# A change to a kernel

A Trainium2 kernel in Tile. Each change is traced through the code before it is run; then its result is given, and at the end why.

## The inputs

From the reference program:

~~~python
D_MODEL = 1024
BATCH = 1
SEQ = 512
DEPTH = 1
D_MIX = D_MODEL
D_ATTN = D_MIX // 2
D_LRU = D_MIX - D_ATTN
HEAD_DIM = 64
V_DIM = 2 * HEAD_DIM
N_ATTN_HEADS = D_ATTN // V_DIM
N_LRU_BLOCKS = 8
LRU_BLOCK = D_LRU // N_LRU_BLOCKS
CONV_WIDTH = 4
CONV_PAD = (CONV_WIDTH // 2, CONV_WIDTH - 1 - CONV_WIDTH // 2)
LRU_C = 8.0
MIX_IN = 3 * D_ATTN + 2 * D_LRU
D_FF = ((8 * D_MODEL // 3 + 127) // 128) * 128
ROPE_THETA = 10000.0
Q_BLOCK = 128
EPS = 1e-6
N_SUB = 3
_first_inputs = first_inputs
_narrow_inputs = first_inputs
DEPTH_2 = 2
GRID_W = 64
CTX_LEN = 256
N_Q_HEADS = 8
N_KV_HEADS = 2
Q_PER_KV = N_Q_HEADS // N_KV_HEADS
ATTN_WIDTH = N_Q_HEADS * HEAD_DIM
KV_WIDTH = N_KV_HEADS * HEAD_DIM
POOL_WINDOWS = (2, 4, 8, 16)
POOL_GROUP = 128
POOL_WIDTH = POOL_GROUP * len(POOL_WINDOWS)
SG_GROUPS = 4
SG_GROUP_WIDTH = 128
SG_CHUNK = 128
SG_WIDTH = SG_GROUPS * SG_GROUP_WIDTH
CONV_WIDTH_2 = 512
CONV_K = 3
EVEN_IN = ATTN_WIDTH + 2 * KV_WIDTH + POOL_WIDTH
TOP_K = 2
def setup_inputs(seed=0):
    out = dict(first_inputs(seed))
    for name, value in second_inputs(seed + 1).items():
        if name != "x":
            out[name + "_2"] = value
    return out
def setup_inputs(seed=0):
    import zlib
    import numpy as np
    out = dict(_drawn_inputs(seed))
    spreads = {}
    factors = {'ctx_2': 5.707,
     'q_gain_2': 8.0,
     'k_gain_2': 8.0,
     'sg_gain_2': 4.797,
     'router_g_b_2': 23.122,
     'router_e_b_2': 24.818,
     'sg_b_2': 3.463}
    for name, (base, spread) in spreads.items():
        noise = np.random.default_rng([zlib.crc32(name.encode()), seed]).standard_normal(out[name].shape)
        drawn = base * np.exp(spread * noise) if base else spread * noise
        out[name] = __import__('jax').numpy.asarray(drawn.astype(out[name].dtype))
    for name, factor in factors.items():
        out[name] = (out[name] * factor).astype(out[name].dtype)
    return out
~~~

## The kernel

This version passes the check below. Parts that the changes do not touch are left out, as marked.

~~~python
from contextlib import ExitStack
import numpy as np
import concourse.bass as bass
import concourse.tile as tile
from concourse import mybir
F32 = mybir.dt.float32
F32R = mybir.dt.float32r
BF16 = mybir.dt.bfloat16
FP16 = mybir.dt.float16
I32 = mybir.dt.int32
AF = mybir.ActivationFunctionType
OP = mybir.AluOpType
AX = mybir.AxisListType
PSUM = bass.MemoryType.PSUM
ET = mybir.EngineType
P = 128
D = 1024
S = 512
KD = D // P
EPS = 1e-6
DFF = 2816
NF = DFF // P
FF_PARTS = (7, 6, 6, 3)
NE = 16
NX = 3
NBLK = 23
NROW = 2 * S
NOROW = 2048.0
NWROW = NE * 6 * P
LAMBDA_INIT = 0.8 - 0.6 * float(np.exp(-0.3 * 0))
VEC = {}
_o = 0
for _n, _w in (
    ("b_ada", 72), ("norm_g", 48), ("mod_b", 96), ("n1g", 16), ("n2g", 16), ("conv_w", 16), ("conv_b", 4),
    ("lru_b", 16), ("lru_lam", 8), ("subln", 1), ("q_gain", 1), ("k_gain", 1), ("pool_scale", 4),
    ("conv2_w", 12), ("rbias", 2), ("invf", 1),
):
    VEC[_n] = (_o, _w)
    _o += _w
NVEC = _o
MAT = {n: i for i, n in enumerate(("ident", "perm1", "perm2", "bd64", "ones1024", "ones128"))}
MC = {}
_o = 0
for _n, _w in (("iota", 128), ("prio", 4), ("one16", 16), ("tok", 8), ("wrow", 6)):
    MC[_n] = _o
    _o += _w
NMC = _o
def halves():
    return (slice(0, 256), slice(256, 512))
class Prog:
    def __init__(self, tc, A, ctx, nk4=27, nhf=5, nraw=3, nw=10, nmv=3):
        self.tc, self.nc, self.A = tc, tc.nc, A
        self.n = 0
        self.cp = ctx.enter_context(tc.tile_pool(name="cp", bufs=1))
        self.k4p = ctx.enter_context(tc.tile_pool(name="k4", bufs=nk4))
        self.rawp = ctx.enter_context(tc.tile_pool(name="raw", bufs=nraw))
        self.wp = ctx.enter_context(tc.tile_pool(name="w", bufs=nw))
        self.mvp = ctx.enter_context(tc.tile_pool(name="mv", bufs=nmv))
        self.hfp = ctx.enter_context(tc.tile_pool(name="hf", bufs=nhf))
        self.smp = ctx.enter_context(tc.tile_pool(name="sm", bufs=2))
        self.psp = ctx.enter_context(tc.tile_pool(name="ps", bufs=1, space=PSUM))
        self.dr = ctx.enter_context(tc.tile_pool(name="dr", bufs=1, space=bass.MemoryType.DRAM))
        self.bgq = []
        self.fixed = None
    def nm(self, s):
        self.n += 1
        return f"{s}_{self.n}"
    def k4(self, dt=F32, s="k4"):
        if self.fixed is not None:
            n = self.roles[s] = self.roles.get(s, -1) + 1
            if (s, n) not in self.fixed:
                self.fixed[s, n] = self.k4p.tile([P, 1024], dt, name=self.nm(s), tag="k4")
            return self.fixed[s, n]
        return self.k4p.tile([P, 1024], dt, name=self.nm(s), tag="k4")
    def raw(self):
        return self.rawp.tile([P, 1024], F32, name=self.nm("raw"), tag="raw")
    def w(self):
        return self.wp.tile([P, 1024], F32R, name=self.nm("w"), tag="w")
    def aux(self, dt=F32, s="aux"):
        return self.mvp.tile([P, 1024], dt, name=self.nm(s), tag="mv")
    def hf(self, dt=F32, s="hf"):
        return self.hfp.tile([P, 256], dt, name=self.nm(s), tag="hf")
    def sq(self):
        return self.hfp.tile([P, 256], F32, name=self.nm("sq"), tag="sq", bufs=3)
    def acc(self):
        return self.hfp.tile([P, 256], F32, name=self.nm("acc"), tag="acc", bufs=2)
    def pg(self, dt=F32, s="pg"):
        return self.hfp.tile([P, 512], dt, name=self.nm(s), tag="pg", bufs=5)
    def sm(self, w, dt=F32, tag=None, bufs=2, p=P):
        return self.smp.tile([p, w], dt, name=self.nm("sm"), tag=tag or f"s{w}", bufs=bufs)
    def cst(self, w, dt=F32, s="c"):
        n = self.nm(s)
        return self.cp.tile([P, w], dt, name=n, tag=n)
    def psa(self, dt=F32):
        return self.psp.tile([P, 512], dt, name=self.nm("pa"), tag="pa", bufs=3)
    def pst(self):
        return self.psp.tile([P, 512], F32, name=self.nm("pt"), tag="pt", bufs=1)
    def psb(self, dt=F32):
        return self.psp.tile([P, 1024], dt, name=self.nm("pb"), tag="pb", bufs=2)
    def vec(self, name, i=0, n=1):
        o = VEC[name][0] + i
        return self.vecs[:, o:o + n]
    def mat(self, name):
        i = MAT[name]
        return self.mats[:, i * P:(i + 1) * P]
    def soon(self, n=400):
        return self.tc.high_priority(offset=n)
    def hilo(self, src, hi, lo):
        self.nc.scalar.copy(hi, src)
        self.nc.vector.tensor_sub(lo, src, hi.bitcast(F32))
    def mm3(self, p, wh, wl, xh, xl, start, stop):
        mm = self.nc.tensor.matmul
        mm(p, wh, xh, start=start, stop=False)
        mm(p, wh, xl, start=False, stop=False)
        mm(p, wl, xh, start=False, stop=stop)
    def wload(self, src, a, w, where="ww"):
        raw = self.raw()
        hi, lo = ({"w": self.w, "k": lambda: self.k4(F32R, "wk"), "a": lambda: self.aux(F32R)}[c]() for c in where)
        n = a * w
        dst = raw[:, :n]
        if a > 1:
            dst = dst.rearrange("p (a w) -> p a w", a=a)
        self.nc.sync.dma_start(dst, src)
        self.hilo(raw[:, :n], hi[:, :n], lo[:, :n])
        return hi, lo
    def wchunk(self, arr, i, where="ww"):
        return self.wload(arr[i], 1, arr.shape[-1], where)
    def setup(self):
        nc, A = self.nc, self.A
        self.x = []
        xt = [self.k4(F32, "x") for _ in range(4)]
        srep = self.k4(F32, "srep")
        nc.sync.dma_start(srep, A["c_rep"][0])
        self.s1 = srep
        nc.scalar.activation(srep, srep, AF.Silu)
        self.vecs = self.cst(NVEC)
        nc.sync.dma_start(self.vecs, A["vecs"])
        self.mats = self.cst(len(MAT) * P)
        nc.sync.dma_start(self.mats, A["mats"])
        for i in range(4):
            nc.sync.dma_start(xt[i], A["xT"][i])
        self.set_x(xt)
        self.xs = self.dr.tile([4, P, 1024], F32, name="xs", tag="xs")
        self.eps = self.cst(1)
        nc.vector.memset(self.eps, EPS)
    def set_x(self, tiles):
        self.xt = tiles
        self.x = [t[:, j * 512:(j + 1) * 512] for t in tiles for j in range(2)]
    def spill_x(self):
        for i, t in enumerate(self.xt):
            self.nc.sync.dma_start(self.xs[i], t)
        self.xt = self.x = None
    def load_x(self):
        tiles = [self.k4(F32, "x") for _ in range(4)]
        for i, t in enumerate(tiles):
            self.nc.sync.dma_start(t, self.xs[i])
        self.set_x(tiles)
    def mv_group(self, arr, g, outs, now=False):
        def step(m):
            def go():
                if now:
                    w = self.k4(F32, "mv")
                else:
                    w = self.aux()
                self.nc.sync.dma_start(w, arr[g * 8 + m])
                for i, (s, dst) in enumerate(outs):
                    last = i == len(outs) - 1
                    junk = w if last else self.k4(F32, "junk")
                    self.nc.vector.scalar_tensor_tensor(
                        junk, w, 1.0, s, op0=OP.mult, op1=OP.mult, accum_out=dst[:, m:m + 1])
# ... lines 171 to 176 left out
    def bg(self, n):
        for _ in range(min(n, len(self.bgq))):
            self.bgq.pop(0)()
    def bg_flush(self):
        self.bg(len(self.bgq))
    def queue(self, fn):
        self.bgq.append(fn)
    def gvec(self, s="gv"):
        return self.cst(8, F32, s)
    def rstd_into(self, out, t, m, ps, n):
        nc = self.nc
        nc.scalar.activation(out, ps, AF.Abs_reciprocal_sqrt, bias=self.eps[:, 0:1], scale=1.0)
        nc.vector.tensor_scalar(m, ps, EPS, -0.5, op0=OP.add, op1=OP.mult)
        nc.vector.tensor_mul(t, out, out)
        nc.vector.tensor_mul(t, t, m)
        nc.vector.scalar_tensor_tensor(out, t, 1.5, out, op0=OP.add, op1=OP.mult)
    def rstd_half(self, acc):
        p = self.pst()
        self.nc.tensor.matmul(p[:, :256], self.mat("ones1024"), acc, start=True, stop=True)
        r, t, m = self.hf(), self.hf(), self.hf()
        self.rstd_into(r, t, m, p[:, :256], 256)
        return r
    def sq_add(self, src, acc, first):
        nc = self.nc
        if first:
            nc.scalar.square(acc, src)
        else:
            s = self.sq()
            nc.scalar.square(s, src)
            nc.gpsimd.tensor_add(acc, acc, s)
    def prenorm(self, hs, acc, G, sh, h, x=None):
        nc = self.nc
        x = x or self.x
        r = self.rstd_half(acc)
        for k in range(KD):
            t = self.hf()
            nc.vector.tensor_mul(t, x[k][:, hs], r)
            if isinstance(h[k], tuple):
                hi, lo = h[k]
                nc.scalar.activation(t, t, AF.Identity, bias=sh[:, k:k + 1], scale=G[:, k:k + 1])
                self.hilo(t, hi[:, hs], lo[:, hs])
            else:
                nc.vector.tensor_scalar(h[k][:, hs], t, G[:, k:k + 1], sh[:, k:k + 1], op0=OP.mult, op1=OP.add)
    def postnorm(self, hs, acc, y, Gp):
        nc = self.nc
        r = self.rstd_half(acc)
        acc2 = self.acc()
        for m in range(KD):
            t = self.hf()
            nc.vector.tensor_mul(t, y[m][:, hs], r)
            xm = self.x[m][:, hs]
            nc.vector.scalar_tensor_tensor(xm, t, Gp[:, m:m + 1], xm, op0=OP.mult, op1=OP.add)
            self.sq_add(xm, acc2, m == 0)
        return acc2
    def alloc_split(self, n=KD):
        out = []
        for i in range(0, n, 2):
            a, b = self.k4(F32R, "hh"), self.k4(F32R, "hl")
            for j in range(2):
                if i + j < n:
                    out.append((a[:, j * 512:(j + 1) * 512], b[:, j * 512:(j + 1) * 512]))
        return out
    def alloc_f32(self, n=KD):
        out = []
        for i in range(0, n, 2):
            a = self.k4(F32, "pg")
            out += [a[:, 0:512], a[:, 512:1024]][:n - i]
        return out
    def ffn(self, h, win, wout, boundary, split=2, bg=0):
# ... lines 246 to 248 left out
        for part, nf in enumerate(FF_PARTS):
# ... lines 250 to 252 left out
            def gate_up(pair, at, cols, n):
# ... lines 254 to 261 left out
                with self.soon():
                    sv = self.pg()[:, :n]
                    nc.scalar.activation(sv, pg[:, :n], AF.Silu)
                    nc.vector.tensor_mul(sv, sv, pu[:, :n])
                    self.hilo(sv, ah, al)
            last = part == len(FF_PARTS) - 1
            first = fs if last else fs[:split] if part == 0 else []
            pairs = []
            if last:
                self.bg_flush()
            for i, f in enumerate(first):
                pairs.append((self.wchunk(win, 2 * f), self.wchunk(win, 2 * f + 1, "kk" if i > 1 else "ww")))
            act = [self.k4(F32R, "act") for f in first]
            if last:
                dn = [self.wchunk(wout[part], i, "ka") for i in range(nf)]
                for hs in halves():
                    for pr, at in zip(pairs, act):
                        gate_up(pr, at, hs, 256)
                    acc = self.acc()
# ... lines 281 to 292 left out
                continue
            for hs in halves() if first else ():
                for pr, at in zip(pairs, act):
                    gate_up(pr, at, hs, 256)
            self.bg(bg * len(first))
            for f in fs[len(first):]:
                at = self.k4(F32R, "act")
                act.append(at)
                gate_up((self.wchunk(win, 2 * f), self.wchunk(win, 2 * f + 1)), at, slice(0, 512), 512)
                self.bg(bg)
            if y is None:
                y = self.alloc_f32()
            for m in range(KD):
# ... lines 306 to 310 left out
                if part == 0:
                    nc.scalar.copy(y[m], py)
                else:
                    nc.vector.tensor_add(y[m], y[m], py)
    def proj_steps(self, p, w, h, cols=slice(0, 512)):
        wh, wl = w
        for k in range(KD):
            ks = slice(k * P, (k + 1) * P)
            self.mm3(p, wh[:, ks], wl[:, ks], h[k][0][:, cols], h[k][1][:, cols], k == 0, k == KD - 1)
            if k % 2 == 1:
                yield 1.3
    def proj(self, *a):
        for _ in self.proj_steps(*a):
            pass
    @staticmethod
    def weave(*streams):
        live = [[0.0, t, g] for g, t in streams]
        while live:
            s = min(live, key=lambda v: v[0] / v[1])
            try:
                s[0] += next(s[2])
            except StopIteration:
                live.remove(s)
    def halfwise(self, items, h, hs):
        for w, evac in items:
            p = self.psa()[:, :256]
            self.proj(p, w, h, hs)
            with self.soon():
                evac(hs, p)
    def tok_half(self, wt, h, hs):
        pp = self.psb()
        out = []
        for b in range(2):
            bs = slice(hs.start + b * P, hs.start + (b + 1) * P)
            p = pp[:, b * 512:b * 512 + 512]
            for k in range(KD):
                wh, wl = wt[k // 2]
                ws = slice((k % 2) * 512, (k % 2) * 512 + 512)
                self.mm3(p, h[k][0][:, bs], h[k][1][:, bs], wh[:, ws], wl[:, ws], k == 0, k == KD - 1)
            out.append(p)
        return out
    def out_proj(self, srcs, arr, evac, done):
        mix = self.alloc_split()
        for k in range(KD):
            self.hilo(srcs[k], mix[k][0], mix[k][1])
        self.load_x()
        wt = [self.wchunk(arr, m, "kk" if m > 4 else "ww") for m in range(KD)]
        for hs in halves():
            acc = self.acc()
            for m in range(KD):
                py = self.psa()[:, :256]
                self.proj(py, wt[m], mix, hs)
                evac(m, hs, py, acc)
            done(hs, acc, mix)
    def rope_tables(self):
        nc = self.nc
        cs = self.k4(F32, "cs")
        pos = self.k4(I32, "pos")
        nc.sync.dma_start(pos[:, :512], self.A["pos"])
        w = self.k4(F32, "ang")
        ang, kk = w[:, :512], w[:, 512:]
# ... lines 372 to 390 left out
        return cs
    def rope(self, src, perm, cos, sin, hi, lo):
        nc = self.nc
        n = src.shape[-1]
        pp = self.psa()[:, :n]
        nc.tensor.matmul(pp, self.mat(perm), src, start=True, stop=True)
        t, u = self.pg()[:, :n], self.pg()[:, :n]
        nc.gpsimd.tensor_mul(t, src, cos)
        nc.vector.tensor_mul(u, pp, sin)
        nc.vector.tensor_add(t, t, u)
        self.hilo(t, hi, lo)
# ... lines 402 to 437 left out
    def lru_chunk(self, c, A, wg, h, arr, iy, rec):
        nc = self.nc
        if A is None:
            A = self.k4(F32, "xc")
# ... lines 442 to 449 left out
        B = self.k4(F32R, "xcs")
        xh, xl = B[:, :512], B[:, 512:]
        self.hilo(xc, xh, xl)
        T = []
# ... lines 454 to 482 left out
        py = self.psa()
# ... lines 484 to 489 left out
        nc.vector.scalar_tensor_tensor(g, g, 1.0, py, op0=OP.add, op1=OP.mult)
# ... lines 491 to 507 left out
        wt = [(self.k4(F32R, "wth"), self.k4(F32R, "wtl")) for _ in range(1)]
# ... lines 509 to 527 left out
        def flip(n, pe):
            pt = self.psa()
            for c in range(4):
                nc.tensor.transpose(pt[:, c * P:(c + 1) * P], pe[:, c * P:(c + 1) * P], self.mat("ident"))
            dst = [t.rearrange("p (c q) -> p c q", c=4)[:, :, (n % 2) * P:(n % 2 + 1) * P] for t in wt[-1]]
            self.hilo(pt.rearrange("p (c q) -> p c q", c=4), dst[0], dst[1])
        def values(half):
            for c in range(4):
                e = slice(hd * P, hd * P + P)
                el = slice(512 + e.start, 512 + e.stop)
                ks = slice(c * 256, c * 256 + 256)
                self.mm3(po[:, half * 256:half * 256 + 256], v[c][:, e], v[c][:, el], wt[-1][0][:, ks], wt[-1][1][:, ks], c == 0, c == 3)
# ... lines 540 to 561 left out
    def mixer1(self, h, cs, evac, done):
        nc, A = self.nc, self.A
        arr = A["mix_in"]
        X = [self.k4(F32, "xc") for _ in range(2)]
# ... lines 566 to 581 left out
        wg = self.wchunk(A["lru_g"], 0)
# ... lines 583 to 588 left out
            def others():
                nonlocal wg, rec
                c = i + 1
                if c < 4:
                    yield from self.diff_qk(c, arr, h, cs, qk[c])
                    if c == 2:
                        wg = self.wchunk(A["lru_g"], 1)
                        rec += self.alloc_f32(2)
                    yield from self.lru_chunk(c, X[c] if c < 2 else None, wg, h, arr, 4 + c, rec[c])
            self.weave((self.diff_head(i, *qk[i], v, att[i]), 11.0), (others(), 25.0))
        self.out_proj(att + rec, A["mix_out"], evac, done)
    def head_norm(self, ps, gain, n):
        nc = self.nc
        sq = self.pg()[:, :n]
        nc.scalar.square(sq, ps)
        pm = self.psa()[:, :n]
        nc.tensor.matmul(pm, self.mat("bd64"), sq, start=True, stop=True)
        r, t = self.pg()[:, :n], self.pg()[:, :n]
        self.rstd_into(r, t, sq, pm, n)
        nc.vector.scalar_tensor_tensor(t, ps, gain, r, op0=OP.mult, op1=OP.mult)
        return t
    def even_mixer(self, h, get_hc, evac, done):
        nc, A = self.nc, self.A
        arr = A["even_in"]
# ... lines 613 to 628 left out
        def put_v(s, n, blk):
            pt = self.psa()[:, :n]
            for b in range(n // P):
                nc.tensor.transpose(pt[:, b * P:(b + 1) * P], s[:, b * P:(b + 1) * P], self.mat("ident"))
            o = slice(blk * P, blk * P + n)
            self.hilo(pt, vh[:, o], vl[:, o])
# ... lines 635 to 649 left out
        def project_q(c):
            if c < 2:
                p = sq[c]
            else:
                p = self.psa()
                yield from self.proj_steps(p, self.wchunk(arr, 2 + c), h)
            q = self.k4(F32R, "q")
            self.rope(self.head_norm(p, self.vec("q_gain"), 512), "perm2", cos, sin, q[:, :512], q[:, 512:])
            qs.append(q)
            yield 1.7
# ... lines 660 to 665 left out
            def heads():
                yield from self.gqa_head(qs[c], slice(0, 64), kv, outs[c])
                yield from self.gqa_head(qs[c], slice(64, 128), kv, outs[c])
            def others():
                if c < 3:
                    yield from project_q(c + 1)
                yield from self.pool_chunk(c, arr, h, pw, edge, pools[c])
            self.weave((heads(), 21.0), (others(), 12.8 if c < 3 else 6.0))
        self.out_proj(outs + pools, A["even_out"], evac, done)
    def gqa_head(self, q, r, kv, out):
# ... lines 676 to 679 left out
        wt = []
        def scores(n):
# ... lines 682 to 684 left out
            for ks in (slice(0, 512), slice(512, 768)):
                self.mm3(sc[:, ks], q[r, qs], q[r, ql], kh[r, ks], kl[r, ks], True, True)
            mx, l = self.sm(1, tag="mx2", bufs=3), self.sm(1, tag="l2", bufs=3)
            nc.vector.tensor_reduce(mx, sc[:, :768], axis=AX.X, op=OP.max)
# ... lines 689 to 694 left out
        def flip(n, pe):
            th, tl, tx = wt[-1]
            pt, pc = self.psa(), self.psa()
            for b in range(6):
                dst = pt[:, b * P:(b + 1) * P] if b < 4 else pc[:, (b - 4) * P:(b - 3) * P]
                nc.tensor.transpose(dst, pe[:, b * P:(b + 1) * P], self.mat("ident"))
            js = slice((n % 2) * P, (n % 2 + 1) * P)
            self.hilo(v3(pt, 4), v3(th, 4)[:, :, js], v3(tl, 4)[:, :, js])
            tx4 = v3(tx, 4)
            self.hilo(v3(pc[:, :256], 2), tx4[:, 0:2, js], tx4[:, 2:4, js])
        def values(half):
            th, tl, tx = wt[-1]
            for b in range(6):
                vs = slice(b * P, (b + 1) * P)
                if b < 4:
                    mh, ml = th[:, b * 256:(b + 1) * 256], tl[:, b * 256:(b + 1) * 256]
                else:
                    mh, ml = tx[:, (b - 4) * 256:(b - 3) * 256], tx[:, (b - 2) * 256:(b - 1) * 256]
                self.mm3(po[:, half * 256:half * 256 + 256], vh[:, vs], vl[:, vs], mh, ml, b == 0, b == 5)
        pe = scores(0)
        yield 1.0
        for n in range(1, 5):
            ne = scores(n) if n < 4 else None
            yield 1.0
            if n % 2 == 1:
                wt.append(tuple(self.k4(F32R, "pt") for _ in range(3)))
            flip(n - 1, pe)
            yield 0.7
# ... lines 723 to 725 left out
            pe = ne
        nc.scalar.copy(out[r, :], po[r, :])
    def pool_chunk(self, g, arr, h, pw, edge, out):
        nc = self.nc
# ... lines 730 to 732 left out
        X = self.k4(F32, "px")
        T = [self.k4(F32, "py") for _ in range(min(g + 1, 2))]
        nc.gpsimd.memset(X[:, 0:8], 0.0)
        nc.gpsimd.memset(X[:, 520:528], 0.0)
        nc.scalar.copy(X[:, 8:520], p)
        src, lo, hi = X, 0, 528
        for lvl in range(g + 1):
            a, b = (1, 0) if lvl == 0 else (1 << (lvl - 1), 1 << (lvl - 1))
            lo, hi = lo + a, hi - b
            dst = T[lvl % 2]
            nc.gpsimd.tensor_add(dst[:, lo:hi], src[:, lo - a:hi - a], src[:, lo + b:hi + b])
            src = dst
        w2 = win // 2
        nc.gpsimd.tensor_mul(src[:, 8:8 + w2], src[:, 8:8 + w2], edge[:, g * 16:g * 16 + w2])
        nc.gpsimd.tensor_mul(src[:, 520 - w2:520], src[:, 520 - w2:520], edge[:, g * 16 + 16 - w2:g * 16 + 16])
        d = self.pg()
        nc.vector.scalar_tensor_tensor(d, src[:, 8:520], 1.0 / win, X[:, 8:520], op0=OP.mult, op1=OP.subtract)
        t = self.k4(F32R, "pd")
        self.hilo(d, t[:, :512], t[:, 512:])
        py = self.psa()
        ws = slice(g * P, (g + 1) * P)
        self.mm3(py, pw[0][:, ws], pw[1][:, ws], t[:, :512], t[:, 512:], True, True)
        nc.vector.tensor_scalar(out, py, self.vec("pool_scale", g), None, op0=OP.mult)
        yield 0.7
    def odd_mixer(self, h, evac, done):
        nc, A = self.nc, self.A
        arr = A["odd_in"]
        yc, yd = self.alloc_f32(4), self.alloc_f32(4)
        sgc = self.k4(F32, "sgc")
        nc.sync.dma_start(sgc, A["sg_rep"])
        sgb, sgg = sgc[:, :512], sgc[:, 512:]
        z0 = [self.pg() for _ in range(2)]
        put = lambda z: lambda hs, p: nc.scalar.copy(z[:, hs], p)
        mul = lambda z: lambda hs, p: nc.vector.tensor_mul(z[:, hs], p, z[:, hs])
        items = [(self.wchunk(arr, 3 * c + i, "ww" if c == 0 or i == 0 else "kk"), f(z0[c])) for c in range(2) for i, f in enumerate((put, mul))]
        b0 = self.pg()
# ... lines 769 to 772 left out
        for c in range(4):
            if c < 2:
                z = z0[c]
            else:
                z = self.pg()
                p = self.psa()
                self.proj(p, self.wchunk(arr, 3 * c), h)
                nc.scalar.copy(z, p)
                p = self.psa()
                self.proj(p, self.wchunk(arr, 3 * c + 1), h)
                nc.vector.tensor_mul(z, p, z)
            zc = self.pg()
            w = lambda j: self.vec("conv2_w", 4 * j + c)
            nc.vector.tensor_scalar(zc, z, w(1), None, op0=OP.mult)
            nc.vector.scalar_tensor_tensor(zc[:, 1:512], z[:, 0:511], w(0), zc[:, 1:512], op0=OP.mult, op1=OP.add)
# ... lines 788 to 796 left out
        for p in self.tok_half(wv, h, slice(0, 256)) + self.tok_half(wv, h, slice(256, 512)):
# ... lines 798 to 808 left out
            t = self.k4(F32R, "vn")
            self.hilo(v, t[:, :512], t[:, 512:])
            vn.append(t)
        sw = self.wchunk(A["sg_w"], 0)
        for g in range(4):
# ... lines 814 to 816 left out
            for n in range(4):
                self.mm3(ps[:, n * P:(n + 1) * P], vn[n][:, gs], vn[n][:, gl], sw[0][:, gs], sw[1][:, gs], True, True)
            s = self.pg()
            nc.vector.tensor_add(s.rearrange("p (n q) -> p n q", n=4), ps.rearrange("p (n q) -> p n q", n=4),
# ... lines 821 to 823 left out
            nc.vector.tensor_mul(yc[g], pu, s)
        self.out_proj(yc + yd, A["odd_out"], evac, done)
    def moe_consts(self):
        nc, A = self.nc, self.A
        t = self.k4(F32, "mc")
        nc.sync.dma_start(t[:, :NMC + 2 * P], A["moe_c"])
        self.mc = self.cst(NMC, F32, "mc")
        nc.vector.tensor_copy(self.mc, t[:, :NMC])
# ... lines 832 to 834 left out
        for l in range(2):
            t = self.cst(160, F32, "rw")
            nc.sync.dma_start(t, A["router_w"][l])
            self.rw.append(t)
        self.ytab = self.dr.tile([NROW, D], F32, name="ytab", tag="ytab")
    def mcv(self, name, n):
        o = MC[name]
        return self.mc[:, o:o + n]
    def router_half(self, l, hs, h, L):
        nc = self.nc
        p = self.psa()
        for k in range(KD):
            nc.tensor.matmul(p[:20, :256], self.rw[l][:, k * 20:(k + 1) * 20], h[k][:, hs], start=k == 0, stop=k == KD - 1)
        nc.vector.tensor_scalar(L[:, hs], p[:20, :256], self.vec("rbias", l)[:20], None, op0=OP.add)
    def table_half(self, i, h, tab):
        nc = self.nc
        for b in (2 * i, 2 * i + 1):
            bs = slice(b * P, (b + 1) * P)
            pt = self.psb()
            for k in range(KD):
                nc.tensor.transpose(pt[:, k * P:(k + 1) * P], h[k][:, bs], self.mat("ident"))
            t = self.k4(F32, "ht")
            nc.scalar.copy(t[:, :512], pt[:, :512])
            nc.vector.tensor_copy(t[:, 512:], pt[:, 512:])
            nc.sync.dma_start(tab[bs, :], t)
    def route(self, L):
        nc = self.nc
        V = nc.vector
        tt = V.tensor_tensor
        sm = lambda w, s, dt=F32: self.sm(w, dt, tag="r_" + s, bufs=1)
        pt = self.psa()
        for b in range(4):
# ... lines 867 to 870 left out
        gl = lg3[:, :, 0:4]
        r4 = lambda t: t.rearrange("p (b e) -> p b e", b=4)
        u4 = lambda t: t.unsqueeze(2)
        bc = lambda t: t.unsqueeze(2).to_broadcast((P, 4, 4))
        prio = self.mcv("prio", 4).unsqueeze(1).to_broadcast((P, 4, 4))
        def first_max(x, m, oh, tmp):
            V.tensor_reduce(u4(m), x, axis=AX.X, op=OP.max)
            tt(r4(oh), x, bc(m), OP.is_ge)
            tt(r4(oh), r4(oh), prio, OP.mult)
            V.tensor_reduce(u4(tmp), r4(oh), axis=AX.X, op=OP.max)
            tt(r4(oh), r4(oh), bc(tmp), OP.is_equal)
# ... lines 882 to 902 left out
        W = sm(8, "W" + str(self.layer))
# ... lines 904 to 909 left out
        E = sm(128, "E")
# ... lines 911 to 940 left out
        for dst, src in ((E8, self.mcv("iota", 16)), (X8, xb)):
            tt(t3, e3, src.unsqueeze(1).to_broadcast((P, 8, 16)), OP.mult)
            V.tensor_reduce(dst.unsqueeze(2), t3, axis=AX.X, op=OP.add)
        q, m8, blk, pm = sm(8, "q"), sm(8, "m8"), sm(8, "blk"), sm(8, "pm")
        V.tensor_scalar(m8, P8, 128.0, None, op0=OP.is_ge)
        V.scalar_tensor_tensor(q, P8, 256.0, m8, op0=OP.is_ge, op1=OP.add)
        V.scalar_tensor_tensor(q, P8, 384.0, q, op0=OP.is_ge, op1=OP.add)
        V.scalar_tensor_tensor(pm, q, -128.0, P8, op0=OP.mult, op1=OP.add)
        tt(blk, X8, q, OP.add)
        tt(blk, blk, E8, OP.subtract)
        tt(blk, blk, m8, OP.mult)
        tt(blk, blk, E8, OP.add)
        pi = self.psa()
        for j in range(8):
            a = self.smp.tile([P, P], FP16, name=self.nm("oa"), tag="oa", bufs=3)
            bm = self.smp.tile([P, 24], FP16, name=self.nm("ob"), tag="ob", bufs=3)
            V.tensor_scalar(a, self.mcv("iota", P), pm[:, j:j + 1], None, op0=OP.is_equal)
            V.tensor_scalar(bm, self.mcv("iota", 24), blk[:, j:j + 1], self.mcv("tok", 8)[:, j:j + 1],
                            op0=OP.is_equal, op1=OP.mult)
            nc.tensor.matmul(pi[:, :24], a, bm, start=j == 0, stop=j == 7)
        rows, low = sm(24, "rows"), sm(24, "low")
        V.tensor_scalar(rows, pi[:, :24], NOROW, None, op0=OP.add)
        oidx = sm(24, "oidx" + str(self.layer), I32)
        V.tensor_copy(oidx, rows)
        V.tensor_scalar(low, rows, float(S), float(-S), op0=OP.is_ge, op1=OP.mult)
        idx = sm(24, "idx" + str(self.layer), I32)
        tt(idx, rows, low, OP.add)
        x7 = sm(7 * 16, "x7")
        x73 = x7.rearrange("p (j e) -> p j e", j=7)
        tt(x73, inc.unsqueeze(1).to_broadcast((P, 7, 16)), self.mcv("iota", 7).unsqueeze(2).to_broadcast((P, 7, 16)), OP.is_le)
        eid = sm(8, "eid")
        V.tensor_reduce(eid[:, 0:7].unsqueeze(2), x73, axis=AX.X, op=OP.add)
        wr = sm(42, "wr" + str(self.layer), I32)
        for j in range(7):
            V.scalar_tensor_tensor(wr[:, 6 * j:6 * j + 6], eid[:, j:j + 1].to_broadcast((P, 6)), float(6 * P),
                                   self.mcv("wrow", 6), op0=OP.mult, op1=OP.add)
        nx = sm(1, "nx" + str(self.layer), I32)
        V.tensor_copy(nx, inc[:, 15:16])
        return W, oidx, idx, wr, nx
    def gather(self, out, table, idx, last):
        self.nc.gpsimd.indirect_dma_start(out=out, out_offset=None, in_=table, in_offset=bass.IndirectOffsetOnAxis(ap=idx, axis=0),
                                          bounds_check=last, oob_is_err=False)
    def moe_weights(self, l, e, tiles):
        wg = self.A[f"moe_w{l}"]
        out = []
        for i in tiles:
            raw = self.raw()
            hi, lo = (self.w(), self.w()) if i % 3 == 0 else (self.k4(F32R, "mwh"), self.k4(F32R, "mwl"))
            if isinstance(e, int):
                self.nc.sync.dma_start(raw, wg[(e * 6 + i) * P:(e * 6 + i + 1) * P, :])
            else:
                self.gather(raw, wg, e[:, i:i + 1], NWROW - 1)
            self.hilo(raw, hi, lo)
            out.append((hi, lo))
        return out
    def block_x(self, st):
        nc = self.nc
        xg = self.aux()
        self.gather(xg, st["tab"], st["idx"][:, st["blk"]:st["blk"] + 1], S - 1)
        pt = self.psb()
        for k in range(KD):
            ks = slice(k * P, (k + 1) * P)
            nc.tensor.transpose(pt[:, ks], xg[:, ks], self.mat("ident"))
        st["x"] = xh, xl = self.k4(F32R, "xh"), self.k4(F32R, "xl")
        self.hilo(pt, xh, xl)
    def block_in(self, st):
        nc = self.nc
        xh, xl = st["x"]
        wt = self.moe_weights(st["l"], st["e"], range(4))
        pg = self.psa()
        for k in range(KD):
            ks = slice(k * P, (k + 1) * P)
            wh, wl = wt[k // 2]
            ws = slice((k % 2) * 512, (k % 2) * 512 + 512)
            self.mm3(pg, xh[:, ks], xl[:, ks], wh[:, ws], wl[:, ws], k == 0, k == KD - 1)
        st["s"] = s = self.hf()
        nc.scalar.activation(s, pg[:, :256], AF.Silu)
        nc.vector.tensor_mul(s, s, pg[:, 256:512])
    def block_out(self, st):
        nc = self.nc
        s, blk = st["s"], st["blk"]
        wt = self.moe_weights(st["l"], st["e"], (4, 5))
        pa = self.psa()
        for c in range(2):
            cs = slice(c * P, (c + 1) * P)
            nc.tensor.transpose(pa[:, cs], s[:, cs], self.mat("ident"))
        ah, al = self.hf(F32R, "ah"), self.hf(F32R, "al")
        self.hilo(pa[:, :256], ah, al)
        py = self.psb()
        for n in range(2):
            ns = slice(n * 512, n * 512 + 512)
            for c in range(2):
                cs = slice(c * P, (c + 1) * P)
                wh, wl = wt[c]
                self.mm3(py[:, ns], ah[:, cs], al[:, cs], wh[:, ns], wl[:, ns], c == 0, c == 1)
        y = self.k4(F32, "ye")
        nc.scalar.copy(y[:, :512], py[:, :512])
        nc.vector.tensor_copy(y[:, 512:], py[:, 512:])
        nc.gpsimd.indirect_dma_start(out=self.ytab, out_offset=bass.IndirectOffsetOnAxis(ap=st["oidx"][:, blk:blk + 1], axis=0),
                                     in_=y, in_offset=None, bounds_check=NROW - 1, oob_is_err=False)
    def blocks(self, sts):
        for i in range(len(sts) + 2):
            if i < len(sts):
                self.block_x(sts[i])
            if 0 <= i - 1 < len(sts):
                self.block_in(sts[i - 1])
            if 0 <= i - 2:
                self.block_out(sts[i - 2])
    def moe(self, l, routed, tab, g2, done):
        nc = self.nc
        W, oidx, idx, wr, nx = routed
        ytab = self.ytab
        block = lambda j, e: {"l": l, "blk": j, "e": e, "idx": idx, "oidx": oidx, "tab": tab}
        dyn = lambda j: wr[:, 6 * j:6 * j + 6]
        nx = nc.values_load(nx[0:1, 0:1], min_val=0, max_val=7)
        self.blocks([block(e, e) for e in range(NE)] + [block(NE + j, dyn(j)) for j in range(NX)])
        self.tc.no_sync_barrier()
        with self.tc.If(nx > NX):
            self.fixed = {}
            for j in range(NX, 7):
                self.roles = {}
                self.blocks([block(NE + j, dyn(j))])
            self.fixed = None
        self.tc.no_sync_barrier()
        for i, hs in enumerate(halves()):
            acc = self.acc()
            for b in (2 * i, 2 * i + 1):
                bs = slice(b * P, (b + 1) * P)
                ys = []
                for c in range(2):
                    t = self.k4(F32, "yc")
                    j = c * 4 + b
                    nc.sync.dma_start(t, ytab[j * P:(j + 1) * P, :])
                    ys.append(t)
                nc.vector.tensor_scalar(ys[0], ys[0], W[:, b:b + 1], None, op0=OP.mult)
                nc.vector.scalar_tensor_tensor(ys[0], ys[1], W[:, 4 + b:5 + b], ys[0], op0=OP.mult, op1=OP.add)
                pt = self.psb()
                for k in range(KD):
                    ks = slice(k * P, (k + 1) * P)
                    nc.tensor.transpose(pt[:, ks], ys[0][:, ks], self.mat("ident"))
                for k in range(KD):
                    xk = self.x[k][:, bs]
                    nc.vector.scalar_tensor_tensor(xk, pt[:, k * P:(k + 1) * P], g2[:, k:k + 1], xk, op0=OP.mult, op1=OP.add)
            if done is not None:
                for k in range(KD):
                    self.sq_add(self.x[k][:, hs], acc, k == 0)
                done(hs, acc)
def program(tc, A, stop=None):
    nc = tc.nc
    with ExitStack() as ctx:
        K = Prog(tc, A, ctx)
        K.setup()
        def finish():
            for k in range(KD):
                nc.sync.dma_start(A["out"][k], K.x[k])
        ada = [K.gvec("ada") for _ in range(9)]
        for g in (1, 0):
            K.mv_group(A["w_ada"], g, [(K.s1, ada[g])], now=True)
        sh1, G1, Gp1 = ([K.gvec("ad") for _ in range(3)] for _ in range(3))
        def pre_vecs(j):
            nc.vector.tensor_add(sh1[j], ada[3 * j], K.vec("b_ada", 24 * j, 8))
            nc.vector.tensor_add(G1[j], ada[3 * j + 1], K.vec("b_ada", 24 * j + 8, 8))
            nc.vector.scalar_tensor_tensor(G1[j], G1[j], 1.0, K.vec("norm_g", 16 * j, 8), op0=OP.add, op1=OP.mult)
        def post_vecs(j, w):
            nc.vector.tensor_add(Gp1[j], ada[3 * j + 2], K.vec("b_ada", 24 * j + 16, 8))
            nc.vector.scalar_tensor_tensor(Gp1[j], Gp1[j], w, K.vec("norm_g", 16 * j + 8, 8), op0=OP.mult, op1=OP.mult)
        pre_vecs(0)
        K.mv_group(A["w_ada"], 2, [(K.s1, ada[2])])
        K.queue(lambda: post_vecs(0, 0.5))
        for j in (1, 2):
            for g in (1, 0):
                K.mv_group(A["w_ada"], 3 * j + g, [(K.s1, ada[3 * j + g])])
            K.queue(lambda j=j: pre_vecs(j))
            K.mv_group(A["w_ada"], 3 * j + 2, [(K.s1, ada[3 * j + 2])])
            K.queue(lambda j=j: post_vecs(j, 1.0 if j == 1 else 0.5))
        def first_h(src, hv, hs_list, G, sh):
            for hs in hs_list:
                acc = K.acc()
                for k in range(KD):
                    K.sq_add(src[k][:, hs], acc, k == 0)
                K.prenorm(hs, acc, G, sh, hv, src)
        h = K.alloc_split()
        first_h(K.x, h, halves(), G1[0], sh1[0])
        class To:
            def __init__(self, G, sh, h=None, split=True, extra=None):
                self.h, self.G, self.sh, self.split, self.extra = h, G, sh, split, extra
            def __call__(self, hs, acc):
                if self.h is None:
                    self.h = K.alloc_split() if self.split else K.alloc_f32()
                K.prenorm(hs, acc, self.G, self.sh, self.h)
                if self.extra:
                    self.extra(hs, self.h)
        def post_boundary(j, nxt):
            def go(hs, acc, y):
                acc2 = K.postnorm(hs, acc, y, Gp1[j])
                if nxt is not None:
                    nxt(hs, acc2)
            return go
        ffw = lambda n: (A[n + "_in"], [A[f"{n}_out{i}"] for i in range(len(FF_PARTS))])
        to = To(G1[1], sh1[1], h)
        cs = [None]
        def pre_mixer1():
            cs[0] = K.rope_tables()
            K.softplus4()
            K.diff_lambda()
# ... lines 1146 to 1150 left out
        y1 = K.alloc_f32
        st = {}
        def evac1(m, hs, py, acc):
            if "y" not in st:
                st["y"] = K.alloc_f32()
            nc.scalar.copy(st["y"][m][:, hs], py)
            K.sq_add(py, acc, m == 0)
        to2 = To(G1[2], sh1[2])
        pb = post_boundary(1, to2 if stop != "mix1" else None)
        def done1(hs, acc, mix):
            to2.h = mix
            pb(hs, acc, st["y"])
        K.mixer1(to.h, cs[0], evac1, done1)
        if stop == "mix1":
            return finish()
        s2, s3 = K.k4(F32, "s2"), K.k4(F32, "s3")
        for t, i in ((s2, 1), (s3, 2)):
            nc.sync.dma_start(t, A["c_rep"][i])
            nc.scalar.activation(t, t, AF.Silu)
        mod = [[K.gvec("mod") for _ in range(6)] for _ in range(2)]
# ... lines 1171 to 1173 left out
        def mod_vecs(l, i):
            for g in range(3 * i, 3 * i + 3):
                nc.vector.tensor_add(mod[l][g], mod[l][g], K.vec("mod_b", 48 * l + 8 * g, 8))
            gn = K.vec(("n1g", "n2g")[i], 8 * l, 8)
            nc.vector.scalar_tensor_tensor(G2[l][i], mod[l][3 * i + 1], 1.0, gn, op0=OP.add, op1=OP.mult)
        def ctx_vecs():
            for g in range(2):
                nc.vector.tensor_add(cmod[g], cmod[g], K.vec("mod_b", 8 * g, 8))
            nc.vector.scalar_tensor_tensor(Gc, cmod[1], 1.0, K.vec("n1g", 0, 8), op0=OP.add, op1=OP.mult)
        for l in range(2):
            for g in range(6):
# ... lines 1185 to 1190 left out
                if g % 3 == 2:
                    K.queue(lambda l=l, i=g // 3: mod_vecs(l, i))
        if stop == "ffn2":
            K.bgq = []
            to3 = None
        else:
            to3 = To(G2[0][0], mod[0][0], to2.h)
        K.queue(K.moe_consts)
        K.ffn(to2.h, *ffw("ffn2"), post_boundary(2, to3), bg=5)
        K.bg_flush()
        if stop == "ffn2":
            return finish()
        h = to3.h
        for l in range(2):
            K.layer = l
            g1, g2 = mod[l][2], mod[l][5]
            def evac2(m, hs, py, acc):
                xm = K.x[m][:, hs]
                nc.vector.scalar_tensor_tensor(xm, py, g1[:, m:m + 1], xm, op0=OP.mult, op1=OP.add)
                K.sq_add(xm, acc, m == 0)
            tab = K.dr.tile([S, D], F32, name=f"tab{l}", tag=f"tab{l}")
            L = K.hfp.tile([20, S], F32, name=f"L{l}", tag="pg", bufs=5)
            def routing(hs, hv):
                K.router_half(l, hs, hv, L)
                K.table_half(hs.start // 256, hv, tab)
            to_moe = To(G2[l][1], mod[l][3], split=False, extra=routing)
            if l == 0:
                def get_hc():
                    ct = [K.k4(F32, "ctx") for _ in range(2)]
                    xc, hc = [], []
                    cp = [(K.k4(F32R, "hch"), K.k4(F32R, "hcl")) for _ in range(2)]
                    for i in range(2):
                        nc.sync.dma_start(ct[i], A["ctxT"][i])
                        for j in range(4):
                            js = slice(j * 256, (j + 1) * 256)
                            xc.append(ct[i][:, js])
                            hc.append((cp[i][0][:, js], cp[i][1][:, js]))
                    first_h(xc, hc, (slice(0, 256),), Gc, cmod[0])
                    return hc
                K.even_mixer(h, get_hc, evac2, (lambda hs, acc, mix: to_moe(hs, acc)) if stop != "mixL0" else (lambda hs, acc, mix: None))
            else:
                K.odd_mixer(h, evac2, (lambda hs, acc, mix: to_moe(hs, acc)) if stop != "mixL1" else (lambda hs, acc, mix: None))
            if stop == f"mixL{l}":
                return finish()
            routed = K.route(L)
            to_next = To(G2[1][0], mod[1][0]) if l == 0 and stop != "moe0" else None
            K.moe(l, routed, tab, g2, to_next)
            if stop == f"moe{l}":
                return finish()
            if l == 0:
                h = to_next.h
        finish()
def _fm(w):
    k, n = w.shape
    return np.ascontiguousarray(w.reshape(k // P, P, n // P, P).transpose(2, 1, 0, 3).reshape(n // P, P, k))
def _tok(w):
    return w.reshape(4, 2, P, 512).transpose(0, 2, 1, 3).reshape(4, P, 1024)
def _cols(v):
    return np.asarray(v).reshape(-1, P).T
def _ffn_layout(w_in, w_out, pre, out):
    g = _fm(w_in[:, :DFF])
    u = _fm(w_in[:, DFF:])
    out[pre + "_in"] = np.stack([g, u], 1).reshape(2 * NF, P, D)
    f0 = 0
    for i, n in enumerate(FF_PARTS):
        o = _fm(w_out[f0 * P:(f0 + n) * P])
        if i == len(FF_PARTS) - 1:
            o = o.transpose(1, 0, 2).reshape(P, n, 1024).transpose(1, 0, 2)
        out[f"{pre}_out{i}"] = o
        f0 += n
def constants():
    m = {n: np.zeros((P, P), np.float32) for n in MAT}
    i = np.arange(P)
    m["ident"][i, i] = 1.0
    for p in range(P):
        d = p % 64
        if d < 32:
            m["perm1"][p + 32, p] = -1.0
        else:
            m["perm1"][p - 32, p] = 1.0
        d = p % 32
        if d < 16:
            m["perm2"][p + 16, p] = -1.0
        else:
            m["perm2"][p - 16, p] = 1.0
    m["bd64"][:64, :64] = 1.0 / 64
    m["bd64"][64:, 64:] = 1.0 / 64
    m["ones1024"][:] = 1.0 / 1024
    m["ones128"][:] = 1.0 / 128
# ... lines 1280 to 1304 left out
def layout(i):
# ... lines 1306 to 1312 left out
    def put(name, a):
        o, w = VEC[name]
        v[:, o:o + w] = a
# ... lines 1316 to 1325 left out
    put("q_gain", np.tile(i["q_gain_2"].reshape(64, 1), (2, 1)))
    put("k_gain", np.tile(i["k_gain_2"].reshape(64, 1), (2, 1)))
# ... lines 1328 to 1369 left out
    out["router_w"] = rw.reshape(2, KD, P, 20).transpose(0, 2, 1, 3).reshape(2, P, 160)
    gu = np.concatenate([i["w_gate_2"], i["w_up_2"]], 3).reshape(2, NE, 4, 2, P, 512).transpose(0, 1, 2, 4, 3, 5)
    dn = i["w_down_2"].reshape(2, NE, 2, P, D)
    mw = np.concatenate([gu.reshape(2, NE, 4, P, 1024), dn], 2).reshape(2, NWROW, 1024)
    out["moe_w0"], out["moe_w1"] = mw
    return {k: np.ascontiguousarray(a) for k, a in out.items()}
OUT_SHAPE = (KD, P, S)
def kernel(**inputs):
    import concourse.bacc as bacc
    from concourse.bass_utils import run_bass_kernel_spmd as run
    arrays = layout(inputs)
    nc = bacc.Bacc("TRN2", target_bir_lowering=False, num_devices=1)
    A, ins = {}, {}
    for name, a in arrays.items():
        ins["in_" + name] = a
        A[name] = nc.dram_tensor("in_" + name, a.shape, mybir.dt.from_np(a.dtype), kind="ExternalInput").ap()
    A["out"] = nc.dram_tensor("out", OUT_SHAPE, F32, kind="ExternalOutput").ap()
    with tile.TileContext(nc) as tc:
        program(tc, A)
    r = run(nc, [ins], core_ids=[0])
# ... lines 1390 to 1392 left out
~~~

## The check

Each version is built for the chip and then run in the instruction-level simulator with its race detector on. The run must end, and the outputs must be finite and agree with the reference within bounds. A version can fail by a data race, a semaphore race, a deadlock, NaN or inf, wrong values, a read of memory that it has not written, or a refusal by the build. The simulator fills memory that was never written with NaN and refuses most reads of bytes that still belong to an earlier tile. Tile gives a tile its slot at its first write; tiles of one tag take their slots in the order in which the code first writes them, while other ready work may be reordered; a deadlock over slots is found when the kernel is built.

## Change 1, to the kernel above

~~~diff
--- before.py
+++ after.py
@@ -48,7 +48,7 @@
 def halves():
     return (slice(0, 256), slice(256, 512))
 class Prog:
-    def __init__(self, tc, A, ctx, nk4=27, nhf=5, nraw=3, nw=10, nmv=3):
+    def __init__(self, tc, A, ctx, nk4=27, nhf=5, nraw=4, nw=9, nmv=3):
         self.tc, self.nc, self.A = tc, tc.nc, A
         self.n = 0
         self.cp = ctx.enter_context(tc.tile_pool(name="cp", bufs=1))
~~~

### Trace

1. The diff has one hunk, the signature of `Prog.__init__`.
 - `nraw` goes from 3 to 4, so tag "raw" (`[P, 1024]` F32) has one slot more.
 - `nw` goes from 10 to 9, so tag "w" (`[P, 1024]` F32R) has one slot fewer.
 - PSUM tags, shapes, indices and DRAM are untouched. `program` calls `Prog(tc, A, ctx)`, so the new defaults apply.

2. Space. A raw slot is 1024 × 4 = 4096 bytes per partition and a w slot is the same. The change is +4096 − 4096 = 0 bytes, so SBUF use is equal to the passing version. This closes at once.

3. Fourth raw slot. `wload` writes raw by `self.nc.sync.dma_start(dst, src)` and reads it in `self.hilo(raw[:, :n], hi[:, :n], lo[:, :n])`. `moe_weights` does likewise, with `gather` in place of the DMA for a dynamic expert. Could a deeper rotation expose a stale read? Each tile is written before its two readers, and Tile draws the dependencies of each slot's reuse. More slots only loosen waiting. Closed by the `hilo` line, the last reader.

4. Ninth w slot, small users. In `ffn` the held pairs are `"kk" if i > 1 else "ww"`, so at most two pairs, 4 w tiles, are kept across halves. The streamed chunk `gate_up((self.wchunk(win, 2 * f), self.wchunk(win, 2 * f + 1)), ...)` takes 4 at a time. In `moe_weights`, `if i % 3 == 0` gives pairs for i = 0 and 3, so 4 tiles per block. `ffn` is partly left out, but the printed holds stay under 9.

5. Ninth w slot, `out_proj`: `wt = [self.wchunk(arr, m, "kk" if m > 4 else "ww") for m in range(KD)]`. For m = 0, 1, 2, 3, 4 the choice is "ww": 5 × 2 = 10 w tiles. The list is built before `for hs in halves()`, and each half runs `self.proj(py, wt[m], mix, hs)` for m = 0..7. So hi and lo of m = 0 have their last read in the second half. With ten slots all five pairs fit exactly. With nine, even after every earlier w tile is released, m = 0..3 take eight, hi of m = 4 takes the ninth (`hilo` writes hi first), and lo of m = 4 has none. It needs a slot whose earliest release is the second half's m = 0 projection.

6. Can that projection run ahead of the first half's m = 4? `mixer1` reaches `out_proj` first, with `evac1`. For m = 4, `mm3` can issue `mm(p, wh, xh)` and `mm(p, wh, xl)` with hi alone, so its `py` takes a "pa" slot; `mm(p, wl, xh)` then waits on lo, so this `py` is never finished or evacuated. Tag "pa" has `bufs=3`. First-half m = 5 and m = 6 use k4 weights and may fill the other two slots.

7. Could m = 5 and 6 hand their slots back? `evac1` does `nc.scalar.copy(st["y"][m][:, hs], py)` and then `K.sq_add(py, acc, m == 0)`. With m > 0, `sq_add` takes `s = self.sq()` and runs `nc.scalar.square(s, src)`. Tiles of tag "sq" are first written in code order, so the squares of m = 5 and 6 come after that of m = 4, which waits on the unfinished `py`. Those two `py` tiles therefore keep their reader outstanding. First-half m = 7 gets no "pa" slot, and second-half m = 0, later in the same tag, gets none either.

8. The cycle: lo of m = 4 waits for a w slot; that slot waits for the second-half m = 0 matmuls; these wait for a "pa" slot behind first-half m = 4..7; those wait for m = 4's evacuation, which waits for lo of m = 4. If the scheduler keeps PE order strictly, the same cycle closes sooner. The extra raw slot does not enter it: its data can arrive, but lo has nowhere to be written.

9. Later calls. `even_mixer` and `odd_mixer` also call `out_proj`. There `evac2` squares `xm` instead of `py`, so "pa" slots could be freed more freely, but mixer1 comes earlier and already cannot be scheduled. Values and races are not affected by slot counts. The omitted parts of `mixer1` and `diff_head` could only hold more w tiles, not fewer than zero.

10. Weighing: the raw growth and the space sum are harmless. The certain fault is ten simultaneously live w tiles against nine slots in the mixer1 output projection. The forecast is a deadlock over slots, found when the kernel is built.

Verdict before the run: it deadlocks (chance of passing: 3 in 100).

### Result

The version deadlocked.

~~~text
DeadlockException: Deadlock detected!
Tile w_889_5100 (needed by I-5103, InstTensorTensor from kernel.py::110) is waiting for a slot of tag 'w' of pool 'w' (bufs=9); all of that tag's slots are held by w_876_5075, w_877_5076, w_879_5081, w_880_5082, w_882_5087, w_883_5088, w_885_5093, w_886_5094, w_888_5099.
Tile aux_1048_6084 (needed by I-6085, InstDMACopy from kernel.py::165) is waiting for a slot of tag 'mv' of pool 'mv' (bufs=3); all of that tag's slots are held by aux_1042_6069, aux_1044_6074, aux_1046_6079.
Tile raw_1029_5845 (needed by I-5848, InstDMACopy from kernel.py::123) is waiting for a slot of tag 'raw' of pool 'raw' (bufs=4); all of that tag's slots are held by raw_1020_5827, raw_1023_5833, raw_1026_5839, raw_887_5098.
Tile pa_917_5328 (needed by I-5329, InstMatmult from kernel.py::113) is waiting for a slot of tag 'pa' of pool 'ps' (bufs=3); all of that tag's slots are held by pa_911_5241, pa_913_5270, pa_915_5299.
If the tiles on a line above must be live at the same time, raise bufs= for their tag or give some of them another tag.
  line 1387, in kernel: with tile.TileContext(nc) as tc:
~~~

## Trying a fix

Steps 5 to 8 found it. w_889_5100 is lo of m = 4; the nine holders are the m = 0..3 pairs and w_888_5099, its hi. pa_917_5328 is m = 7's output, blocked behind pa_911, pa_913 and pa_915. One "ww" pair in `out_proj` must move to "kk".

~~~diff
--- before.py
+++ after.py
@@ -355,5 +355,5 @@
             self.hilo(srcs[k], mix[k][0], mix[k][1])
         self.load_x()
-        wt = [self.wchunk(arr, m, "kk" if m > 4 else "ww") for m in range(KD)]
+        wt = [self.wchunk(arr, m, "kk" if m > 3 else "ww") for m in range(KD)]
         for hs in halves():
             acc = self.acc()
~~~

Four pairs now hold 8 of 9 w slots. In mixer1's output projection k4 holds mix 8, x 4, weights 8, y 4 and perhaps srep 1: 25 of 27. The even and odd calls hold 24 with the f32 h, leaving 3 for the ht tiles. SBUF is unchanged. The remaining risk is a left-out part of `odd_mixer` or `even_mixer` that keeps five w pairs across halves; its three printed ones take 6 slots. Chance of passing: 80 in 100.

The patched version passed the check.

The run confirms that nine w slots serve the whole kernel, `ffn` included; the patched version was not run on a chip. The patch cures the fault, keeps both sizes and gives up two k4 slots during `out_proj`. "must move" is false: moving lo of m = 4 alone, with "wk", would leave nine w tiles for the nine slots. `nw=10` would also hold all ten, though it undoes that half, and the printed text does not show that SBUF has room for another 4096 bytes per partition. "The remaining risk" also overlooks the last part of `ffn`. The left-out mixer parts were guessed at.

## Why change 1 failed

The deciding rule, from the message and the code, is that tiles live at once need as many slots of their tag, unless one can be released without the tile that waits. Before the change, `nw=10` matched the ten tiles of `out_proj` exactly, with none to spare. The patch restores a fit by lowering the count to eight, not by raising the slots: a cure.

On a chip. The build stops while the instructions are being ordered, so no program exists and nothing reaches a chip.

The trace in hindsight. Step 5 decided it, and steps 6 to 8 hold: the "pa" slots close the way to the first release.

Step 4 is false in its count of the pairs that `ffn` holds; its counts for the streamed chunk and for `moe_weights` are right. "at most two pairs, 4 w tiles": a pair is two `wchunk` calls, so two pairs hold 8. "the printed holds stay under 9": in the last part the first `wchunk` of the third pair also defaults to "ww", giving 10 if `fs` has the three entries of `FF_PARTS`. The patched version passed with nine slots, so that hold does not deadlock. Likely the second half's gate projection of the first pair can run ahead and free a slot, but the lines of `gate_up` that would show it are left out.

Step 9's freer "pa" release under `evac2` was not tested: the patched version no longer has ten w tiles there either.

To carry over. When a pool's `bufs` is lowered, count the tiles of that tag that are held together, for example by a list built before a loop that rereads it, taking hi and lo and default arguments into account. Then check whether the tiles needed for the first release, here the "pa" outputs, can still be obtained.
